# A change to a kernel

A Trainium2 kernel in Tile for eight cores. Each change is traced through the code before it is run; then its result is given, and at the end why.

## The inputs

From the reference program:

~~~python
D_MODEL = 1024
BATCH = 1
SEQ = 256
DEPTH = 2
DN_HEADS = 4
DN_DK = 128
DN_DV = 128
DN_CONV = 4
DN_CHUNK = 64
DN_WIDTH = DN_HEADS * DN_DV
POOL_WINDOWS = (2, 4, 8, 16)
POOL_GROUP = 128
POOL_WIDTH = POOL_GROUP * len(POOL_WINDOWS)
SA_HEADS = 4
SA_HEAD_DIM = 128
SA_WIDTH = SA_HEADS * SA_HEAD_DIM
IDX_HEADS = 4
IDX_DIM = 64
TOPK_MAX = 256
Q_BLOCK = 128
ROPE_THETA = 10000.0
NORM_EPS = 1e-6
N_BRANCH = 3
BRANCH_WIDTH = 512
SPLIT_SIZES = (DN_WIDTH, DN_WIDTH, DN_WIDTH, DN_WIDTH, DN_HEADS, DN_HEADS,
               POOL_WIDTH, POOL_WIDTH,
               SA_WIDTH, SA_WIDTH, SA_WIDTH, SA_WIDTH, IDX_HEADS * IDX_DIM, IDX_DIM, IDX_HEADS,
               N_BRANCH * D_MODEL)
IN_WIDTH = sum(SPLIT_SIZES)
kernel_name = 'hybrid_deltanet_pool_dsa'
_drawn_inputs = setup_float32
def setup_float32(seed: int = 0) -> dict:
    key = jax.random.key(0)
    ks = jax.random.split(key, 16)
    f32 = jnp.float32
    x = jax.random.normal(ks[0], (BATCH, SEQ, D_MODEL), f32)
    norm_g = 1.0 + 0.02 * jax.random.normal(ks[1], (DEPTH, D_MODEL), f32)
    w_in = jax.random.normal(ks[2], (DEPTH, D_MODEL, IN_WIDTH), f32) * D_MODEL ** -0.5
    gate_b = 0.02 * jax.random.normal(ks[3], (DEPTH, N_BRANCH, D_MODEL), f32)
    conv_w = jax.random.normal(ks[4], (DEPTH, DN_CONV, 3 * DN_WIDTH), f32) * DN_CONV ** -0.5
    a_log = jnp.log(jax.random.uniform(ks[5], (DEPTH, DN_HEADS), f32, minval=1.0, maxval=16.0))
    dt = jnp.exp(jax.random.uniform(ks[6], (DEPTH, DN_HEADS), f32, minval=float(np.log(1e-3)), maxval=float(np.log(1e-1))))
    dt_bias = dt + jnp.log(-jnp.expm1(-dt))
    dn_onorm = 1.0 + 0.02 * jax.random.normal(ks[7], (DEPTH, DN_DV), f32)
    pool_w = jax.random.normal(ks[8], (DEPTH, len(POOL_WINDOWS), POOL_GROUP, POOL_GROUP), f32) * POOL_GROUP ** -0.5
    pool_scale = 1.0 + 0.1 * jax.random.normal(ks[9], (DEPTH, POOL_WIDTH), f32)
    q_norm = 1.0 + 0.02 * jax.random.normal(ks[10], (DEPTH, SA_HEAD_DIM), f32)
    k_norm = 1.0 + 0.02 * jax.random.normal(ks[11], (DEPTH, SA_HEAD_DIM), f32)
    w_branch = jax.random.normal(ks[12], (DEPTH, N_BRANCH, BRANCH_WIDTH, D_MODEL), f32) * BRANCH_WIDTH ** -0.5
    w_out = jax.random.normal(ks[13], (DEPTH, D_MODEL, D_MODEL), f32) * D_MODEL ** -0.5
    return {'x': x, 'norm_g': norm_g, 'w_in': w_in, 'gate_b': gate_b, 'conv_w': conv_w,
            'a_log': a_log, 'dt_bias': dt_bias, 'dn_onorm': dn_onorm, 'pool_w': pool_w,
            'pool_scale': pool_scale, 'q_norm': q_norm, 'k_norm': k_norm,
            'w_branch': w_branch, 'w_out': w_out}
def setup_float32(seed=0):
    import zlib
    import numpy as np
    out = dict(_drawn_inputs(seed))
    spreads = {}
    factors = {'gate_b': 8.0, 'dn_onorm': 6.107, 'q_norm': 8.0, 'k_norm': 8.0}
    for name, (base, spread) in spreads.items():
        noise = np.random.default_rng([zlib.crc32(name.encode()), seed]).standard_normal(out[name].shape)
        drawn = base * np.exp(spread * noise) if base else spread * noise
        out[name] = jnp.asarray(drawn.astype(out[name].dtype))
    for name, factor in factors.items():
        out[name] = (out[name] * factor).astype(out[name].dtype)
    return out
def setup_inputs():
    return {k: jnp.asarray(v).astype(jnp.bfloat16) for k, v in setup_float32(0).items()}
~~~

## The kernel

This version passes the check below. Parts that the changes do not touch are left out, as marked.

~~~python
import numpy as np
import ml_dtypes
from concourse import mybir
import concourse.bass as bass
ACT = mybir.ActivationFunctionType
ALU = mybir.AluOpType
AX = mybir.AxisListType
F32 = mybir.dt.float32
BF = mybir.dt.bfloat16
GROUPS = [list(range(8))]
T = 256
EPS = 1e-6
NEG = -1e30
SENT = -3e38
NF = 1152
STAGES = ((1, 2), (2, 8), (8, 32), (32, 128))
def input_shard_spec():
    return {}
def make_consts():
    bf = ml_dtypes.bfloat16
    p = np.arange(128)
    c = {}
    neg = []
    for inner, outer in STAGES:
        same = (p[:, None] // outer) == (p[None] // outer)
# ... lines 26 to 28 left out
    later = p[None, :] > p[:, None]
    def rope(d):
        inv = 10000.0 ** (-np.arange(0, d, 2, dtype=np.float32) / d)
        a = np.arange(T, dtype=np.float32)[:, None] * inv.astype(np.float32)[None]
        f = lambda x: np.ascontiguousarray(x.reshape(2, 128, d // 2).transpose(1, 0, 2)).astype(np.float32)
        return np.stack([f(np.cos(a)), f(np.sin(a))], 2)
# ... lines 35 to 45 left out
def kernel(tc, ins, outs):
    nc = tc.nc
    out = outs[0]
    V, S, G, PE, SY = nc.vector, nc.scalar, nc.gpsimd, nc.tensor, nc.sync
# ... lines 50 to 53 left out
    with tc.sbuf_pool(name="keep", bufs=1) as kp, tc.sbuf_pool(name="work", bufs=2) as wp, \
            tc.psum_pool(name="ps", bufs=1) as pp:
        def bank(i, shape, dt=F32, name="p"):
            return pp.tile(shape, dt, name=name, tag=f"b{i}", bufs=1)
        cB = kp.tile([128, 5, 128], BF, name="cB")
        SY.dma_start(out=cB[:], in_=cn["cB"][:])
        identb, neg = cB[:, 0, :], cB[:, 1:5, :]
        xt = kp.tile([128, 2, 1024], BF, name="xt")
        for t in range(2):
            SY.dma_start(out=xt[:, t, :], in_=ins["x"][0, t * 128:(t + 1) * 128, :])
        grow = kp.tile([16, 128], BF, name="grow")
        S.dma_start(out=grow[:], in_=ins["norm_g"].rearrange("l (k p) -> (l k) p", p=128))
        rows = kp.tile([50, 128], BF, name="rows")
        V.memset(rows[0:18, :], 0.0)
        S.dma_start(out=rows[18:24, :], in_=ins["gate_b"][:, :, bass.ds(pid * 128, 128)].rearrange("l n p -> (l n) p"))
        S.dma_start(out=rows[24:26, :], in_=ins["pool_scale"][:, bass.ds(h * 128, 128)])
# ... lines 70 to 72 left out
        cF = kp.tile([128, NF], F32, name="cF")
        identf, id2 = cF[:, 0:128], cF[:, 0:256]
# ... lines 75 to 77 left out
        alb = kp.tile([128, 2, 2, 4], BF, name="alb")
        onehot = kp.tile([128, 4], F32, name="onehot")
        warm = kp.tile([1, 1], F32, name="warm")
        G.memset(warm[:], 0.0)
        S.activation(warm[:], warm[:], ACT.Tanh)
        onesf = kp.tile([128, 128], F32, name="onesf")
        V.memset(onesf[:], 1.0)
        onesb = kp.tile([128, 1], BF, name="onesb")
        V.memset(onesb[:], 1.0)
        mhalf = kp.tile([128, 4], F32, name="mhalf")
        V.memset(mhalf[:], -0.5)
        phalf = kp.tile([128, 4], F32, name="phalf")
        V.memset(phalf[:], 0.5)
        payB = kp.tile([128, T], BF, name="payB")
        G.memset(payB[:], 0.0)
        W = []
        for l in range(2):
            d = {}
            d["main"] = [kp.tile([128, 8, 128], BF, name=f"wm{l}_{i}") for i in range(4)]
            d["ext"] = kp.tile([128, 8, 324], BF, name=f"we{l}")
            d["u"] = kp.tile([128, 8, 128], BF, name=f"wu{l}", tag="wu")
            d["zp"] = kp.tile([128, 8, 128], BF, name=f"wz{l}", tag="wz")
            d["gate"] = [kp.tile([128, 8, 128], BF, name=f"wg{l}_{i}") for i in range(3)]
            d["br"] = kp.tile([128, 12, 128], BF, name=f"wb{l}")
            d["out"] = kp.tile([128, 8, 128], BF, name=f"wo{l}")
            d["poolw"] = kp.tile([128, 128], BF, name=f"wp{l}")
            W.append(d)
        poolm = kp.tile([128, 2, T], BF, name="poolm")
        qkn = kp.tile([128, 2, 2, 128], BF, name="qkn")
        onr = kp.tile([128, 2, 128], BF, name="onr")
        r = pid // 4
        def wload(dst, l, col, n, eng=SY):
            eng.dma_start(out=dst, in_=w_in[l, :, bass.ds(col, n)].rearrange("(k p) c -> p k c", p=128))
        def load_main(l):
            d = W[l]
            wload(d["ext"][:, :, 0:324], l, 2048 + r * 3080, 324)
            for i in (1, 2, 0, 3):
                wload(d["main"][i][:], l, i * 512 + h * 128 + r * 3080, 128)
                if l == 0 and i == 1:
                    SY.dma_start(out=cF[:], in_=cn["cF"][:])
                if l == 0 and i == 2:
                    SY.dma_start(out=alb[:, 0], in_=ins["a_log"][:, :].partition_broadcast(128))
                    SY.dma_start(out=alb[:, 1], in_=ins["dt_bias"][:, :].partition_broadcast(128))
                    SY.dma_start(out=onehot[:], in_=cn["onehot"][bass.ds(h, 1), :, :].rearrange("o p s -> p (o s)"))
                    SY.dma_start(out=qkn[:, :, 0, :], in_=ins["q_norm"][:, :].partition_broadcast(128))
                    SY.dma_start(out=qkn[:, :, 1, :], in_=ins["k_norm"][:, :].partition_broadcast(128))
                    SY.dma_start(out=onr[:], in_=ins["dn_onorm"][:, :].partition_broadcast(128))
        def load_pool(l):
            d = W[l]
            if l == 0:
                SY.dma_start(out=poolm[:], in_=cn["poolm"][bass.ds(h, 1), :, :, :].rearrange("o p s t -> p (o s) t"))
            wload(d["u"][:], l, 2056 + h * 128, 128)
            wload(d["zp"][:], l, 2568 + h * 128, 128)
            SY.dma_start(out=d["poolw"][:], in_=ins["pool_w"][l, bass.ds(h, 1), :, :].rearrange("o p c -> p (o c)"))
        def load_gates(l):
            for n in range(3):
                wload(W[l]["gate"][n][:], l, 5452 + n * 1024 + pid * 128, 128)
        def load_tail(l):
            d = W[l]
            SY.dma_start(out=d["br"][:], in_=w_br[l, :, :, bass.ds(pid * 128, 128)].rearrange("n (k p) c -> p (n k) c", p=128))
            SY.dma_start(out=d["out"][:], in_=w_out[l, :, bass.ds(pid * 128, 128)].rearrange("(k p) c -> p k c", p=128))
# ... lines 139 to 142 left out
        x_own = kp.tile([128, 2, 128], BF, name="x_own")
        SY.dma_start(out=x_own[:], in_=ins["x"][0, :, bass.ds(pid * 128, 128)].rearrange("(t p) c -> p t c", p=128))
        load_main(1)
        gk = kp.tile([128, 16], F32, name="gk")
        pgk = bank(5, [128, 16], BF, "pgk")
        PE.transpose(pgk[:], grow[:], cB[0:16, 0, 0:16])
        V.tensor_copy(gk[:], pgk[:])
        pat = "R p f -> S p R f"
        buf = lambda nm, shp, dt: kp.tile(shp, dt, name=nm)
        xhi = [kp.tile([128, 8, T], BF, name="xhi0")]
        xlo = [kp.tile([128, 8, T], BF, name="xlo0")]
        xss = buf("xss", [128, 8, 2], F32)
        ssx = [buf(f"ssx{l}", [128, 2], F32) for l in range(2)]
        wz = kp.tile([128, 512], BF, name="wzero")
        V.memset(wz[:], 0.0)
        def keep_warm(n):
            for _ in range(n):
                pw = bank(7, [128, 512], F32, "pw")
                PE.matmul(pw[:], wz[:, 0:128], wz[:], start=True, stop=True)
        keep_warm(9)
        pxT = [bank(6 + q, [128, 4, T], BF, "pxT") for q in range(2)]
        for k in range(8):
            for t in range(2):
                PE.transpose(pxT[k // 4][:, k % 4, t * 128:(t + 1) * 128], xt[:, t, k * 128:(k + 1) * 128], identb)
            if k % 3 == 2:
                S.activation(xhi[0][:, k, :], pxT[k // 4][:, k % 4, :], ACT.Copy, scale=gk[:, k:k + 1])
            else:
                V.tensor_scalar(xhi[0][:, k, :], pxT[k // 4][:, k % 4, :], gk[:, k:k + 1], None, ALU.mult)
        jk0 = kp.tile([128, 1024], BF, name="jk0")
        for t in range(2):
            S.activation(jk0[:], xt[:, t, :], ACT.Square, accum_out=ssx[0][:, t:t + 1])
            S.copy(xlo[0][:, t * 4:(t + 1) * 4, :], pxT[t][:])
        colv = kp.tile([128, 50], F32, name="colv")
        pcol = bank(4, [128, 50], BF, "pcol")
        PE.transpose(pcol[:], rows[:], cB[0:50, 0, 0:50])
        V.tensor_copy(colv[:], pcol[:])
        gb = kp.tile([128, 6], F32, name="gb")
        V.tensor_scalar(gb[:], colv[:, 18:24], 0.5, None, ALU.mult)
        psh = kp.tile([128, 2], F32, name="psh")
        V.tensor_scalar(psh[:], colv[:, 24:26], 0.5, None, ALU.mult)
        on5 = kp.tile([128, 2, 128], F32, name="on5")
        G.tensor_scalar(on5[:], onr[:], 0.5, None, ALU.mult)
        xres = kp.tile([128, T], F32, name="xres0")
        for l in range(2):
            d = W[l]
            L = f"_{l}"
            k1 = lambda nm, shp, dt: kp.tile(shp, dt, name=nm + L, tag=nm)
            xh, xl = xhi[0], xlo[0]
            rstd = k1("rstd", [128, 2], F32)
            rstdb = k1("rstdb", [128, T], F32)
            payA = k1("payA", [128, T], BF)
            yA = kp.tile([128, 8, T], BF, name=f"yA{l}", tag="yA")
            yB = kp.tile([128, 8, T], BF, name=f"yB{l}", tag="yB")
            tg = k1("tg", [128, 3, T], F32)
            def mk_rstd():
                if l == 1:
                    V.tensor_reduce(ssx[1][:], xss[:].rearrange("p k t -> p t k"), AX.X, ALU.add)
                ms = k1("ms", [128, 2], F32)
                V.tensor_scalar(ms[:], ssx[l][:], 1.0 / 1024, EPS, ALU.mult, ALU.add)
                G.tensor_tensor(rstd[:], ms[:], mhalf[:, 0:2], ALU.pow)
            def bcast_rows(ps, col):
                for t in range(2):
                    PE.matmul(ps[:, t * 128:(t + 1) * 128], col[:, t:t + 1].to_broadcast([128, 128]), identf,
                              start=True, stop=True)
            def chan(ps, wblk):
                for k in range(8):
                    PE.matmul(ps, wblk[:, k, :], xh[:, k, :], start=(k == 0), stop=(k == 7))
            def tok(ps, wsl, t, lo=False):
                n = 16 if lo else 8
                for i in range(n):
                    s_ = xh if i < 8 else xl
                    PE.matmul(ps, s_[:, i % 8, t * 128:(t + 1) * 128], wsl(i % 8), start=(i == 0), stop=(i == n - 1))
            def silu2(dst, src, shape, nm):
                th = wp.tile(shape, F32, name="th" + nm)
                S.activation(th[:], src, ACT.Tanh, scale=0.5)
                V.scalar_tensor_tensor(dst, th[:], 1.0, src, ALU.add, ALU.mult)
            def gate(n, bk, pool):
                pg = bank(bk, [128, T], F32, "pg")
                chan(pg[:], d["gate"][n])
                gz = wp.tile([128, T], F32, name="gz")
                if pool:
                    gr = wp.tile([128, T], F32, name="gr")
                    S.copy(gr[:], pg[:])
                    G.tensor_tensor(gz[:], gr[:], rstdb[:], ALU.mult)
                else:
                    V.tensor_tensor(gz[:], pg[:], rstdb[:], ALU.mult)
                S.activation(tg[:, n, :], gz[:], ACT.Tanh, bias=gb[:, l * 3 + n:l * 3 + n + 1], scale=0.5)
            def mk_cdiag(ll):
                cd = kp.tile([128, 3, 4, 128], BF, name=f"cdiag{ll}")
                for i in (1, 0, 2):
                    for j in range(4):
                        c0 = 26 + i * 8 + ll * 4 + j
                        V.tensor_scalar(cd[:, i, j, :], identb, colv[:, c0:c0 + 1], None, ALU.mult)
                return cd
            def dn():
                cdiag = cds[0] if l else mk_cdiag(0)
                xc = [k1(f"xc{i}", [128, T + 4], BF) for i in range(3)]
                for i in range(3):
                    G.memset(xc[i][:, 0:4], 0.0)
                pj = [None] * 3
                pj[1] = bank(0, [128, T], F32, "pk")
                chan(pj[1][:], d["main"][1])
                kraw = k1("kraw", [128, T], F32)
                S.copy(kraw[:], pj[1][:])
                pba = bank(6, [128, 2, 8], F32, "pba")
                for t in range(2):
                    tok(pba[:, t, :], lambda k: d["ext"][:, k, 0:8], t)
                prb = bank(7, [128, T], F32, "prb")
                bcast_rows(prb[:], rstd)
                S.copy(rstdb[:], prb[:])
                V.tensor_tensor(xc[1][:, 4:T + 4], kraw[:], prb[:], ALU.mult)
                oh = onehot[:].unsqueeze(1)
# ... lines 255 to 283 left out
                act = [k1(f"act{i}", [128, T], BF) for i in range(3)]
                def conv(i, bk):
                    pc = bank(bk, [128, T], F32, "pc")
                    for j in range(4):
                        PE.matmul(pc[:], cdiag[:, i, j, :], xc[i][:, 1 + j:1 + j + T], start=(j == 0), stop=(j == 3))
                    silu2(act[i][:], pc[:], [128, T], f"c{i}")
# ... lines 290 to 318 left out
                def ev(t, which, ps, nm):
                    o = wp.tile([128, 128], BF, name=f"{nm}{t}")
                    if (t + which) % 2 == 0:
                        S.copy(o[:], ps[:])
                    else:
                        V.tensor_copy(o[:], ps[:])
                    return o
                def inv(first):
                    pass
                E, ET = [None, None], [None, None]
                for t in range(2):
                    e0 = wp.tile([128, 128], BF, name=f"E{t}")
                    V.tensor_tensor(e0[:], identb, Lm[0][:, t, :], ALU.add)
                    ps = bank(2 + 2 * t, [128, 128], F32, "pi0")
                    PE.matmul(ps[:], identb, identb, start=True, stop=False)
                    PE.matmul(ps[:], Lm[0][:, t, :], identb, start=False, stop=True)
                    E[t], ET[t] = e0, ev(t, 0, ps, "ET")
                def proj_conv(i, b0, b1):
                    p = bank(b0, [128, T], F32, "pq")
                    chan(p[:], d["main"][i])
                    V.tensor_tensor(xc[i][:, 4:T + 4], p[:], rstdb[:], ALU.mult)
                    conv(i, b1)
# ... lines 341 to 343 left out
                ikn = k1("ikn", [128, 2], F32)
                V.tensor_scalar(ikn[:], nk[:], 1.0 / 16, None, ALU.mult)
                ik = k1("ik", [128, 2], F32)
                G.tensor_tensor(ik[:], ikn[:], phalf[:, 0:2], ALU.pow)
                b = k1("b", [128, 2, 128], BF)
                ptv = bank(0, [128, 2, 128], BF, "ptv")
                for t in range(2):
                    PE.transpose(ptv[:, t, :], act[2][:, t * 128:(t + 1) * 128], identb)
                    S.activation(b[:, t, :], ptv[:, t, :], ACT.Copy, scale=ik[:, t:t + 1])
                for n in range(1, 4):
                    N, NT, P, Q = [None] * 2, [None] * 2, [None] * 2, [None] * 2
                    for t in range(2):
# ... lines 356 to 360 left out
                    for t in range(2):
                        pa = bank(2 + 2 * t, [128, 128], F32, "pP")
                        pb = bank(3 + 2 * t, [128, 128], F32, "pQ")
                        PE.matmul(pa[:], identb, E[t][:], start=True, stop=False)
                        PE.matmul(pa[:], NT[t][:], E[t][:], start=False, stop=True)
                        PE.matmul(pb[:], identb, identb, start=True, stop=False)
                        PE.matmul(pb[:], N[t][:], NT[t][:], start=False, stop=True)
                        P[t], Q[t] = ev(t, 0, pa, "P"), ev(t, 1, pb, "Q")
                    for t in range(2):
# ... lines 370 to 376 left out
                    if n == 1:
# ... lines 378 to 392 left out
                        nq = k1("nq", [128, 2], F32)
                        V.tensor_scalar(nq[:], pnq[:], 0.25 * EPS * 128, EPS * EPS * 128, ALU.mult, ALU.add)
                        pzz = bank(0, [128, 2, 128], F32, "pzz")
                        for t in range(2):
                            tok(pzz[:, t, :], lambda k: d["main"][3][:, k, :], t)
                        zz = k1("zz", [128, 2, 128], F32)
                        for t in range(2):
                            S.activation(zz[:, t, :], pzz[:, t, :], ACT.Copy, scale=rstd[:, t:t + 1])
                        zs1 = k1("zs1", [128, 2, 128], F32)
                        silu2(zs1[:], zz[:], [128, 2, 128], "z")
                        zs = k1("zs", [128, 2, 128], F32)
                        G.tensor_tensor(zs[:], zs1[:], on5[:, l:l + 1, :].to_broadcast([128, 2, 128]), ALU.mult)
                    if n == 2:
                        ut = k1("ut", [128, 2, 128], BF)
                        pu = bank(1, [128, 2, 128], F32, "pu")
                        for t in range(2):
                            tok(pu[:, t, :], lambda k: d["u"][:, k, :], t)
                            S.activation(ut[:, t, :], pu[:, t, :], ACT.Copy, scale=rstd[:, t:t + 1])
                        ppl = bank(6, [128, T], F32, "ppl")
                        for t in range(2):
                            PE.matmul(ppl[:], ut[:, t, :], poolm[:, t, :], start=(t == 0), stop=(t == 1))
                        pld = k1("pld", [128, T], BF)
                        S.copy(pld[:], ppl[:])
                        pzp = bank(7, [128, T], F32, "pzp")
                        chan(pzp[:], d["zp"])
# ... lines 418 to 422 left out
                        PE.matmul(pmx[:], d["poolw"][:], pld[:], start=True, stop=True)
                        V.scalar_tensor_tensor(payB[:], pmx[:], psh[:, l:l + 1], zps[:], ALU.mult, ALU.mult)
                z = [k1(f"z{t}", [128, 128], BF) for t in range(2)]
                yo = k1("yo", [128, 2, 128], BF)
                so = [k1(f"so{t}", [128, 1], F32) for t in range(2)]
                ro = [k1(f"ro{t}", [128, 1], F32) for t in range(2)]
                def finish_tok(t, po, bk):
                    junk = wp.tile([128, 128], F32, name="junk")
                    S.activation(junk[:], po[:], ACT.Square, accum_out=so[t][:])
                    V.scalar_tensor_tensor(so[t][:], so[t][:], 1.0 / 128, nq[:, t:t + 1], ALU.mult, ALU.add)
                    G.tensor_tensor(ro[t][:], so[t][:], mhalf[:, 0:1], ALU.pow)
                    V.scalar_tensor_tensor(yo[:, t, :], po[:], ro[t][:], zs[:, t, :], ALU.mult, ALU.mult)
                    pt = bank(bk, [128, 128], BF, "pty")
                    PE.transpose(pt[:], yo[:, t, :], identb)
                    V.tensor_copy(payA[:, t * 128:(t + 1) * 128], pt[:])
# ... lines 438 to 450 left out
                V.tensor_copy(z[1][:], pz2[:])
                PE.matmul(po1[:], A1[:], z[1][:], start=False, stop=True)
                finish_tok(1, po1, 3)
                finish_tok(0, po0, 2)
                gate(0, 0, False)
                gate(1, 1, False)
                gate(2, 6, False)
                if l == 0:
                    cds.append(mk_cdiag(1))
            def mk_rope(ll):
                r = []
                for i in range(2):
                    c_ = kp.tile([128, 2, 4, 64], F32, name=f"rg{ll}_{i}")
                    for t in range(2):
                        G.tensor_tensor(c_[:, t], qkn[:, ll].rearrange("p i (a b) -> p (i a) b", a=2),
                                        ropea[:, t, i:i + 1, :].to_broadcast([128, 4, 64]), ALU.mult)
                    r.append(c_)
                return r
            def sa():
                if l == 0:
                    for k in range(8):
                        V.scalar_tensor_tensor(xl[:, k, :], xl[:, k, :], gk[:, k:k + 1], xh[:, k, :], ALU.mult, ALU.subtract)
                rot = [k1(f"rot{t}", [128, 6, 64], F32) for t in range(2)]
                sidx = [k1(f"sidx{t}", [128, 324], F32) for t in range(2)]
                iT = [k1(f"iT{t}", [128, 3, 128], F32) for t in range(2)]
                qkT = k1("qkT", [128, 2, T], F32)
                vt = k1("vt", [128, 2, 128], BF)
                cm, nc_ = [cm1[:, 128:256], cm1], [ncm1[:, 128:256], ncm1]
                cur = [k1(f"cur{t}", [128, 128 * (t + 1)], F32) for t in range(2)]
                pi = []
                for t in range(2):
                    pi.append(bank(t, [128, 324], F32, "pi"))
                if l:
                    for t in range(2):
                        tok(pi[t][:], lambda k: d["ext"][:, k, 0:324], t, lo=True)
                else:
                    for s_, i0 in ((xh, 0), (xl, 8)):
                        for t in range(2):
                            for k in range(8):
                                PE.matmul(pi[t][:], s_[:, k, t * 128:(t + 1) * 128], d["ext"][:, k, 0:324],
                                          start=(i0 + k == 0), stop=(i0 + k == 15))
                for t in range(2):
                    S.activation(sidx[t][:], pi[t][:], ACT.Copy, scale=rstd[:, t:t + 1])
                    xv = sidx[t][:, 0:320].rearrange("p (a i) -> p a i", i=32)
                    m1 = wp.tile([128, 10, 32], F32, name="m1")
                    m2 = wp.tile([128, 10, 32], F32, name="m2")
# ... lines 497 to 500 left out
                    v2 = m2[:].rearrange("p (a b) i -> p a b i", b=2)
                    V.tensor_tensor(rot[t][:, 0:5, 0:32], v1[:, :, 0, :], v2[:, :, 1, :], ALU.subtract)
                    V.tensor_tensor(rot[t][:, 0:5, 32:64], v1[:, :, 1, :], v2[:, :, 0, :], ALU.add)
                    V.tensor_copy(rot[t][:, 5, :], rot[t][:, 4, :])
                    pt = bank(3 + t, [128, 3, 128], F32, "pti")
                    for i in range(3):
                        PE.transpose(pt[:, i, :], rot[t][:, 2 * i:2 * i + 2, :].rearrange("p a b -> p (a b)"), identf)
                    S.copy(iT[t][:], pt[:])
                for t in range(2):
                    n = 128 * (t + 1)
                    prev = cm[t]
                    for g_ in range(2):
                        pd = bank((5, 6, 7, 0)[t * 2 + g_], [128, 2, n], F32, "pd")
                        for e in range(2):
                            hh = g_ * 2 + e
                            lo = e * 64
                            for s in range(t + 1):
                                PE.matmul(pd[:, e, s * 128:(s + 1) * 128], iT[t][lo:lo + 64, g_, :], iT[s][lo:lo + 64, 2, :],
                                          start=True, stop=True)
                            rl = wp.tile([128, n], F32, name=f"rl{t}")
                            S.activation(rl[:], pd[:, e, :], ACT.Relu)
                            V.scalar_tensor_tensor(cur[t][:], rl[:], sidx[t][:, 320 + hh:321 + hh], prev[:] if hh else prev, ALU.mult, ALU.add)
                            prev = cur[t]
                pv = bank(2, [128, 2, 128], F32, "pv")
                for tt in range(2):
                    tok(pv[:, tt, :], lambda k: d["main"][2][:, k, :], tt)
                    S.activation(vt[:, tt, :], pv[:, tt, :], ACT.Copy, scale=rstd[:, tt:tt + 1])
                m8 = [k1(f"m8{t}", [128, 8], F32) for t in range(2)]
                for rd in range(8):
                    for t in (1, 0):
                        V.max(m8[t][:], cur[t][:])
                        V.match_replace(cur[t][:], m8[t][:], cur[t][:], SENT)
                ncm = []
                for t in range(2):
                    ncm.append(k1(f"ncm{t}", [128, 128 * (t + 1)], F32))
                    V.scalar_tensor_tensor(ncm[t][:], cur[t][:], -2e38, nc_[t], ALU.is_gt, ALU.max)
                rg = rgs if l else mk_rope(0)
                for tt in range(2):
                    qk(tt, rg, qkT)
                prb = bank(2, [128, T], F32, "prb")
                bcast_rows(prb[:], rstd)
                S.copy(rstdb[:], prb[:])
                pzc = bank(2, [128, T], F32, "pzc")
                chan(pzc[:], d["main"][3])
                zr = k1("zr", [128, T], F32)
                S.copy(zr[:], pzc[:])
                zc = k1("zc", [128, T], F32)
                G.tensor_tensor(zc[:], zr[:], rstdb[:], ALU.mult)
                th = k1("thz", [128, T], F32)
                S.activation(th[:], zc[:], ACT.Tanh, scale=0.5)
                zcs = k1("zcs", [128, T], F32)
                G.tensor_tensor(zcs[:], th[:], zc[:], ALU.mult)
                G.tensor_tensor(zcs[:], zcs[:], zc[:], ALU.add)
                sc = 128.0 ** -0.5
                for t in range(2):
                    n = 128 * (t + 1)
                    pl = bank(5 + t, [128, n], F32, "pl")
                    PE.matmul(pl[:], qkT[:, 0, t * 128:(t + 1) * 128], qkT[:, 1, 0:n], start=True, stop=True)
                    lg = wp.tile([128, n], F32, name=f"lg{t}")
                    V.scalar_tensor_tensor(lg[:], ncm[t][:], NEG, pl[:], ALU.mult, ALU.add)
                    mx = wp.tile([128, 1], F32, name="mx")
                    V.tensor_reduce(mx[:], lg[:], AX.X, ALU.max)
                    V.tensor_scalar(mx[:], mx[:], -sc, None, ALU.mult)
                    pe_ = wp.tile([128, n], BF, name=f"pe{t}")
                    rs = wp.tile([128, 1], F32, name="rs")
# ... lines 566 to 568 left out
                    pT_ = wp.tile([128, 2, 128], BF, name="pTs")
# ... lines 570 to 583 left out
            def qk(t, rg, qkT):
                pq = bank((1, 3)[t], [128, 2, 128], F32, "pqk")
                for i in range(2):
                    tok(pq[:, i, :], lambda k: d["main"][i][:, k, :], t, lo=True)
                sqs = wp.tile([128, 2], F32, name="sqs")
                jk = wp.tile([128, 128], F32, name="junk")
                for i in range(2):
                    S.activation(jk[:], pq[:, i, :], ACT.Square, scale=rstd[:, t:t + 1], accum_out=sqs[:, i:i + 1])
                G.tensor_scalar(sqs[:], sqs[:], 1.0 / 128, EPS, ALU.mult, ALU.add)
                rq = wp.tile([128, 2], F32, name="rq")
                G.tensor_tensor(rq[:], sqs[:], mhalf[:, 0:2], ALU.pow)
                G.tensor_tensor(rq[:], rq[:], rstd[:, t:t + 1].to_broadcast([128, 2]), ALU.mult)
                xn = wp.tile([128, 2, 128], F32, name="xn")
                for i in range(2):
                    S.activation(xn[:, i, :], pq[:, i, :], ACT.Copy, scale=rq[:, i:i + 1])
                xv = xn[:].rearrange("p i (a b) -> p (i a) b", a=2)
                m1 = wp.tile([128, 4, 64], F32, name="n1")
                m2 = wp.tile([128, 4, 64], F32, name="n2")
                G.tensor_tensor(m1[:], xv, rg[0][:, t], ALU.mult)
                G.tensor_tensor(m2[:], xv, rg[1][:, t], ALU.mult)
                v1 = m1[:].rearrange("p (i a) b -> p i a b", a=2)
                v2 = m2[:].rearrange("p (i a) b -> p i a b", a=2)
                rt = wp.tile([128, 2, 128], F32, name="rt")
                G.tensor_tensor(rt[:, :, 0:64], v1[:, :, 0, :], v2[:, :, 1, :], ALU.subtract)
                G.tensor_tensor(rt[:, :, 64:128], v1[:, :, 1, :], v2[:, :, 0, :], ALU.add)
                pt = bank(4, [128, 2, 128], F32, "ptq")
                for i in range(2):
                    PE.transpose(pt[:, i, :], rt[:, i, :], identf)
                S.copy(qkT[:, :, t * 128:(t + 1) * 128], pt[:])
            if l == 0:
                cds, rgs = [], []
            mk_rstd()
            with tc.If(pid < 4, preferred_fallthrough_block=True, label=f"arm{l}") as cmp:
                dn()
            with cmp.Else():
                sa()
            if l == 0:
                idf2 = kp.tile([128, 128], F32, name="idf2")
                G.tensor_scalar(idf2[:], identf, 2.0, None, ALU.mult)
                gch = kp.tile([128, 1], F32, name="gch")
                V.tensor_scalar(gch[:], gk[:, bass.ds(pid + 8, 1)], 0.5, None, ALU.mult)
                for t in range(2):
                    pt = bank(6 + t, [128, 128], BF, "tpb")
                    PE.transpose(pt[:], x_own[:, t, :], identb)
                    S.copy(xres[:, t * 128:(t + 1) * 128], pt[:])
            with tc.collective(replica_groups=GROUPS, shared_outs=[yB[:], yA[:]], sems=2) as cc:
                ib = cc.remote_dma_broadcast_einops(yB[:], payB[:], remote_sem=cc.sems[0], repeat=pat)
                ia = cc.remote_dma_broadcast_einops(yA[:], payA[:], remote_sem=cc.sems[1], repeat=pat)
                cc.wait_inc(cc.sems[0], ib, acquire=[yB[:]])
                cc.wait_inc(cc.sems[1], ia, acquire=[yA[:]])
            pay_m = k1("pay_m", [128, T], BF)
            tmp = [None] * 3
            for n in (1, 0, 2):
                pm = bank(n, [128, T], F32, "pm")
# ... lines 638 to 640 left out
                tmp[n] = wp.tile([128, T], F32, name=f"tm{n}")
                V.scalar_tensor_tensor(tmp[n][:], tg[:, n, :], 1.0, pm[:], ALU.add, ALU.mult)
            macc = k1("macc", [128, T], F32)
            V.tensor_tensor(macc[:], tmp[0][:], tmp[1][:], ALU.add)
            V.tensor_tensor(pay_m[:], macc[:], tmp[2][:], ALU.add)
            mT = kp.tile([128, 8, T], BF, name=f"mT{l}", tag="mT")
            with tc.collective(replica_groups=GROUPS, shared_outs=[mT[:]], sems=1) as cc:
                im = cc.remote_dma_broadcast_einops(mT[:], pay_m[:], remote_sem=cc.sems[0], repeat=pat)
                cc.wait_inc(cc.sems[0], im, acquire=[mT[:]])
            if l == 0:
                px = bank(3, [128, T], F32, "px")
                PE.matmul(px[:], idf2[:], xres[:], start=True, stop=False)
                for k in range(8):
                    PE.matmul(px[:], d["out"][:, k, :], mT[:, k, :], start=False, stop=(k == 7))
                pay_hi = kp.tile([128, T], BF, name="pay_hi")
                V.tensor_scalar(pay_hi[:], px[:], gch[:], None, ALU.mult)
                sq = kp.tile([128, T], F32, name="sq")
                S.activation(sq[:], px[:], ACT.Square, scale=0.5)
                pss = bank(4, [128, 2], F32, "pss")
                for t in range(2):
                    PE.matmul(pss[:, t:t + 1], sq[:, t * 128:(t + 1) * 128], onesf[:, 0:1], start=True, stop=True)
                pay_lo = kp.tile([128, T], BF, name="pay_lo")
                V.scalar_tensor_tensor(pay_lo[:], px[:], gch[:], pay_hi[:], ALU.mult, ALU.subtract)
                pay_ss = kp.tile([128, 2], F32, name="pay_ss")
                V.tensor_copy(pay_ss[:], pss[:])
                xnew = kp.tile([128, T], F32, name="xres1")
                S.activation(xnew[:], px[:], ACT.Copy, scale=0.5)
                with tc.collective(replica_groups=GROUPS, shared_outs=[xhi[0][:], xss[:], xlo[0][:]], sems=3) as cc:
                    i0 = cc.remote_dma_broadcast_einops(xhi[0][:], pay_hi[:], remote_sem=cc.sems[0], repeat=pat)
                    i1 = cc.remote_dma_broadcast_einops(xss[:], pay_ss[:], remote_sem=cc.sems[1], repeat=pat)
                    i2 = cc.remote_dma_broadcast_einops(xlo[0][:], pay_lo[:], remote_sem=cc.sems[2], repeat=pat)
                    cc.wait_inc(cc.sems[0], i0, acquire=[xhi[0][:]])
                    cc.wait_inc(cc.sems[1], i1, acquire=[xss[:]])
                    cc.wait_inc(cc.sems[2], i2, acquire=[xlo[0][:]])
                marker = kp.tile([128, 8, 2], F32, name="marker")
                SY.dma_start(out=marker[:], in_=xss[:])
                load_pool(1)
                load_gates(1)
                load_tail(1)
            else:
                pay_o = kp.tile([128, 2, 128], BF, name="pay_o")
                xresT = kp.tile([128, 2, 128], F32, name="xresT")
                for t in range(2):
                    pt = bank(6 + t, [128, 128], F32, "tpx")
                    PE.transpose(pt[:], xnew[:, t * 128:(t + 1) * 128], identf)
                    S.copy(xresT[:, t, :], pt[:])
                for t in range(2):
                    px = bank(3 + t, [128, 128], F32, "px")
                    for k in range(8):
                        PE.matmul(px[:], mT[:, k, t * 128:(t + 1) * 128], d["out"][:, k, :], start=(k == 0), stop=(k == 7))
                    V.scalar_tensor_tensor(pay_o[:, t, :], px[:], 0.5, xresT[:, t, :], ALU.mult, ALU.add)
                og = kp.tile([128, 8, 256], BF, name="og")
                with tc.collective(replica_groups=GROUPS, shared_outs=[og[:]], sems=1) as cc:
# ... lines 694 to 699 left out
~~~

## The check

Each version is built for the chip and then run in the instruction-level simulator with its race detector on. The run must end, and the outputs must be finite and agree with the reference within bounds. A version can fail by a data race, a semaphore race, a deadlock, NaN or inf, wrong values, a read of memory that it has not written, or a refusal by the build. The simulator fills memory that was never written with NaN and refuses most reads of bytes that still belong to an earlier tile. Tile gives a tile its slot at its first write; tiles of one tag take their slots in the order in which the code first writes them, while other ready work may be reordered; a deadlock over slots is found when the kernel is built.

## Change 1, to the kernel above

~~~diff
--- before.py
+++ after.py
@@ -144,45 +144,48 @@
         SY.dma_start(out=x_own[:], in_=ins["x"][0, :, bass.ds(pid * 128, 128)].rearrange("(t p) c -> p t c", p=128))
         load_main(1)
         gk = kp.tile([128, 16], F32, name="gk")
-        pgk = bank(5, [128, 16], BF, "pgk")
-        PE.transpose(pgk[:], grow[:], cB[0:16, 0, 0:16])
-        V.tensor_copy(gk[:], pgk[:])
+        colv = kp.tile([128, 50], F32, name="colv")
+        gb = kp.tile([128, 6], F32, name="gb")
+        psh = kp.tile([128, 2], F32, name="psh")
+        on5 = kp.tile([128, 2, 128], F32, name="on5")
+        jk0 = kp.tile([128, 1024], BF, name="jk0")
+        wz = kp.tile([128, 512], BF, name="wzero")
+        G.memset(wz[:], 0.0)
+        idb2 = kp.tile([128, 128], BF, name="idb2")
+        G.tensor_scalar(idb2[:], identb, 2.0, None, ALU.mult)
         pat = "R p f -> S p R f"
         buf = lambda nm, shp, dt: kp.tile(shp, dt, name=nm)
         xhi = [kp.tile([128, 8, T], BF, name="xhi0")]
         xlo = [kp.tile([128, 8, T], BF, name="xlo0")]
         xss = buf("xss", [128, 8, 2], F32)
         ssx = [buf(f"ssx{l}", [128, 2], F32) for l in range(2)]
-        wz = kp.tile([128, 512], BF, name="wzero")
-        V.memset(wz[:], 0.0)
-        def keep_warm(n):
+        def keep_warm(n, bk):
+            pw = bank(bk, [128, 512], F32, "pw")
             for _ in range(n):
-                pw = bank(7, [128, 512], F32, "pw")
                 PE.matmul(pw[:], wz[:, 0:128], wz[:], start=True, stop=True)
-        keep_warm(9)
-        pxT = [bank(6 + q, [128, 4, T], BF, "pxT") for q in range(2)]
-        for k in range(8):
+        def first_x(lo):
+            keep_warm(6, 6)
+            pgk = bank(7, [128, 16], BF, "pgk")
+            PE.transpose(pgk[:], grow[:], cB[0:16, 0, 0:16])
+            V.tensor_copy(gk[:], pgk[:])
+            for k in range(8):
+                px_ = bank(k, [128, T], BF, "pxT")
+                for t in range(2):
+                    PE.transpose(px_[:, t * 128:(t + 1) * 128], xt[:, t, k * 128:(k + 1) * 128], identb)
+                if k in (1, 4, 7):
+                    V.tensor_scalar(xhi[0][:, k, :], px_[:], gk[:, k:k + 1], None, ALU.mult)
+                else:
+                    S.activation(xhi[0][:, k, :], px_[:], ACT.Copy, scale=gk[:, k:k + 1])
+                if lo:
+                    V.scalar_tensor_tensor(xlo[0][:, k, :], px_[:], gk[:, k:k + 1], xhi[0][:, k, :], ALU.mult, ALU.subtract)
             for t in range(2):
-                PE.transpose(pxT[k // 4][:, k % 4, t * 128:(t + 1) * 128], xt[:, t, k * 128:(k + 1) * 128], identb)
-            if k % 3 == 2:
-                S.activation(xhi[0][:, k, :], pxT[k // 4][:, k % 4, :], ACT.Copy, scale=gk[:, k:k + 1])
-            else:
-                V.tensor_scalar(xhi[0][:, k, :], pxT[k // 4][:, k % 4, :], gk[:, k:k + 1], None, ALU.mult)
-        jk0 = kp.tile([128, 1024], BF, name="jk0")
-        for t in range(2):
-            S.activation(jk0[:], xt[:, t, :], ACT.Square, accum_out=ssx[0][:, t:t + 1])
-            S.copy(xlo[0][:, t * 4:(t + 1) * 4, :], pxT[t][:])
-        colv = kp.tile([128, 50], F32, name="colv")
-        pcol = bank(4, [128, 50], BF, "pcol")
-        PE.transpose(pcol[:], rows[:], cB[0:50, 0, 0:50])
-        V.tensor_copy(colv[:], pcol[:])
-        gb = kp.tile([128, 6], F32, name="gb")
-        V.tensor_scalar(gb[:], colv[:, 18:24], 0.5, None, ALU.mult)
-        psh = kp.tile([128, 2], F32, name="psh")
-        V.tensor_scalar(psh[:], colv[:, 24:26], 0.5, None, ALU.mult)
-        on5 = kp.tile([128, 2, 128], F32, name="on5")
-        G.tensor_scalar(on5[:], onr[:], 0.5, None, ALU.mult)
-        xres = kp.tile([128, T], F32, name="xres0")
+                S.activation(jk0[:], xt[:, t, :], ACT.Square, accum_out=ssx[0][:, t:t + 1])
+        def columns():
+            pcol = bank(2, [128, 50], BF, "pcol")
+            PE.transpose(pcol[:], rows[:], cB[0:50, 0, 0:50])
+            V.tensor_copy(colv[:], pcol[:])
+            V.tensor_scalar(gb[:], colv[:, 18:24], 0.5, None, ALU.mult)
+            V.tensor_scalar(psh[:], colv[:, 24:26], 0.5, None, ALU.mult)
         for l in range(2):
             d = W[l]
             L = f"_{l}"
@@ -235,6 +238,13 @@
                         V.tensor_scalar(cd[:, i, j, :], identb, colv[:, c0:c0 + 1], None, ALU.mult)
                 return cd
             def dn():
+                if l == 0:
+                    first_x(False)
+                    mk_rstd()
+                    columns()
+                    G.tensor_scalar(on5[:], onr[:], 0.5, None, ALU.mult)
+                else:
+                    keep_warm(3, 6)
                 cdiag = cds[0] if l else mk_cdiag(0)
                 xc = [k1(f"xc{i}", [128, T + 4], BF) for i in range(3)]
                 for i in range(3):
@@ -349,6 +359,7 @@
                 ptv = bank(0, [128, 2, 128], BF, "ptv")
                 for t in range(2):
                     PE.transpose(ptv[:, t, :], act[2][:, t * 128:(t + 1) * 128], identb)
+                for t in range(2):
                     S.activation(b[:, t, :], ptv[:, t, :], ACT.Copy, scale=ik[:, t:t + 1])
                 for n in range(1, 4):
                     N, NT, P, Q = [None] * 2, [None] * 2, [None] * 2, [None] * 2
@@ -407,6 +418,7 @@
                         pu = bank(1, [128, 2, 128], F32, "pu")
                         for t in range(2):
                             tok(pu[:, t, :], lambda k: d["u"][:, k, :], t)
+                        for t in range(2):
                             S.activation(ut[:, t, :], pu[:, t, :], ACT.Copy, scale=rstd[:, t:t + 1])
                         ppl = bank(6, [128, T], F32, "ppl")
                         for t in range(2):
@@ -468,8 +480,10 @@
                 return r
             def sa():
                 if l == 0:
-                    for k in range(8):
-                        V.scalar_tensor_tensor(xl[:, k, :], xl[:, k, :], gk[:, k:k + 1], xh[:, k, :], ALU.mult, ALU.subtract)
+                    first_x(True)
+                    mk_rstd()
+                else:
+                    keep_warm(3, 6)
                 rot = [k1(f"rot{t}", [128, 6, 64], F32) for t in range(2)]
                 sidx = [k1(f"sidx{t}", [128, 324], F32) for t in range(2)]
                 iT = [k1(f"iT{t}", [128, 3, 128], F32) for t in range(2)]
@@ -512,18 +526,23 @@
                     for g_ in range(2):
                         pd = bank((5, 6, 7, 0)[t * 2 + g_], [128, 2, n], F32, "pd")
                         for e in range(2):
+                            lo = e * 64
+                            for s_ in range(t + 1):
+                                PE.matmul(pd[:, e, s_ * 128:(s_ + 1) * 128], iT[t][lo:lo + 64, g_, :], iT[s_][lo:lo + 64, 2, :],
+                                          start=True, stop=True)
+                        rl = wp.tile([128, 2, n], F32, name=f"rl{t}")
+                        for e in range(2):
                             hh = g_ * 2 + e
-                            lo = e * 64
-                            for s in range(t + 1):
-                                PE.matmul(pd[:, e, s * 128:(s + 1) * 128], iT[t][lo:lo + 64, g_, :], iT[s][lo:lo + 64, 2, :],
-                                          start=True, stop=True)
-                            rl = wp.tile([128, n], F32, name=f"rl{t}")
-                            S.activation(rl[:], pd[:, e, :], ACT.Relu)
-                            V.scalar_tensor_tensor(cur[t][:], rl[:], sidx[t][:, 320 + hh:321 + hh], prev[:] if hh else prev, ALU.mult, ALU.add)
+                            S.activation(rl[:, e, :], pd[:, e, :], ACT.Relu)
+                            V.scalar_tensor_tensor(cur[t][:], rl[:, e, :], sidx[t][:, 320 + hh:321 + hh], prev[:] if hh else prev, ALU.mult, ALU.add)
                             prev = cur[t]
+                rg = rgs if l else mk_rope(0)
+                for tt in range(2):
+                    qk(tt, rg, qkT)
                 pv = bank(2, [128, 2, 128], F32, "pv")
                 for tt in range(2):
                     tok(pv[:, tt, :], lambda k: d["main"][2][:, k, :], tt)
+                for tt in range(2):
                     S.activation(vt[:, tt, :], pv[:, tt, :], ACT.Copy, scale=rstd[:, tt:tt + 1])
                 m8 = [k1(f"m8{t}", [128, 8], F32) for t in range(2)]
                 for rd in range(8):
@@ -534,9 +553,8 @@
                 for t in range(2):
                     ncm.append(k1(f"ncm{t}", [128, 128 * (t + 1)], F32))
                     V.scalar_tensor_tensor(ncm[t][:], cur[t][:], -2e38, nc_[t], ALU.is_gt, ALU.max)
-                rg = rgs if l else mk_rope(0)
-                for tt in range(2):
-                    qk(tt, rg, qkT)
+                if l == 0:
+                    columns()
                 prb = bank(2, [128, T], F32, "prb")
                 bcast_rows(prb[:], rstd)
                 S.copy(rstdb[:], prb[:])
@@ -612,20 +630,16 @@
                 S.copy(qkT[:, :, t * 128:(t + 1) * 128], pt[:])
             if l == 0:
                 cds, rgs = [], []
-            mk_rstd()
+            else:
+                mk_rstd()
             with tc.If(pid < 4, preferred_fallthrough_block=True, label=f"arm{l}") as cmp:
                 dn()
             with cmp.Else():
                 sa()
             if l == 0:
-                idf2 = kp.tile([128, 128], F32, name="idf2")
-                G.tensor_scalar(idf2[:], identf, 2.0, None, ALU.mult)
                 gch = kp.tile([128, 1], F32, name="gch")
                 V.tensor_scalar(gch[:], gk[:, bass.ds(pid + 8, 1)], 0.5, None, ALU.mult)
-                for t in range(2):
-                    pt = bank(6 + t, [128, 128], BF, "tpb")
-                    PE.transpose(pt[:], x_own[:, t, :], identb)
-                    S.copy(xres[:, t * 128:(t + 1) * 128], pt[:])
+            keep_warm(4, 7)
             with tc.collective(replica_groups=GROUPS, shared_outs=[yB[:], yA[:]], sems=2) as cc:
                 ib = cc.remote_dma_broadcast_einops(yB[:], payB[:], remote_sem=cc.sems[0], repeat=pat)
                 ia = cc.remote_dma_broadcast_einops(yA[:], payA[:], remote_sem=cc.sems[1], repeat=pat)
@@ -644,27 +658,33 @@
             V.tensor_tensor(macc[:], tmp[0][:], tmp[1][:], ALU.add)
             V.tensor_tensor(pay_m[:], macc[:], tmp[2][:], ALU.add)
             mT = kp.tile([128, 8, T], BF, name=f"mT{l}", tag="mT")
+            keep_warm(4, 7)
             with tc.collective(replica_groups=GROUPS, shared_outs=[mT[:]], sems=1) as cc:
                 im = cc.remote_dma_broadcast_einops(mT[:], pay_m[:], remote_sem=cc.sems[0], repeat=pat)
                 cc.wait_inc(cc.sems[0], im, acquire=[mT[:]])
             if l == 0:
                 px = bank(3, [128, T], F32, "px")
-                PE.matmul(px[:], idf2[:], xres[:], start=True, stop=False)
+                pxt = [bank(4 + t, [128, 128], F32, "pxt") for t in range(2)]
+                for t in range(2):
+                    PE.matmul(px[:, t * 128:(t + 1) * 128], x_own[:, t, :], idb2[:], start=(t == 0), stop=False,
+                              skip_group_check=True)
+                for t in range(2):
+                    PE.matmul(pxt[t][:], idb2[:], x_own[:, t, :], start=True, stop=False)
                 for k in range(8):
-                    PE.matmul(px[:], d["out"][:, k, :], mT[:, k, :], start=False, stop=(k == 7))
+                    PE.matmul(px[:], d["out"][:, k, :], mT[:, k, :], start=False, stop=(k == 7), skip_group_check=True)
+                for t in range(2):
+                    for k in range(8):
+                        PE.matmul(pxt[t][:], mT[:, k, t * 128:(t + 1) * 128], d["out"][:, k, :], start=False, stop=(k == 7))
                 pay_hi = kp.tile([128, T], BF, name="pay_hi")
                 V.tensor_scalar(pay_hi[:], px[:], gch[:], None, ALU.mult)
-                sq = kp.tile([128, T], F32, name="sq")
-                S.activation(sq[:], px[:], ACT.Square, scale=0.5)
-                pss = bank(4, [128, 2], F32, "pss")
-                for t in range(2):
-                    PE.matmul(pss[:, t:t + 1], sq[:, t * 128:(t + 1) * 128], onesf[:, 0:1], start=True, stop=True)
+                pay_ss = kp.tile([128, 2], F32, name="pay_ss")
+                for t in range(2):
+                    S.activation(jk0[:, 0:128], pxt[t][:], ACT.Square, scale=0.5, accum_out=pay_ss[:, t:t + 1])
                 pay_lo = kp.tile([128, T], BF, name="pay_lo")
                 V.scalar_tensor_tensor(pay_lo[:], px[:], gch[:], pay_hi[:], ALU.mult, ALU.subtract)
-                pay_ss = kp.tile([128, 2], F32, name="pay_ss")
-                V.tensor_copy(pay_ss[:], pss[:])
-                xnew = kp.tile([128, T], F32, name="xres1")
-                S.activation(xnew[:], px[:], ACT.Copy, scale=0.5)
+                xresT = kp.tile([128, 2, 128], F32, name="xresT")
+                for t in range(2):
+                    S.activation(xresT[:, t, :], pxt[t][:], ACT.Copy, scale=0.5)
                 with tc.collective(replica_groups=GROUPS, shared_outs=[xhi[0][:], xss[:], xlo[0][:]], sems=3) as cc:
                     i0 = cc.remote_dma_broadcast_einops(xhi[0][:], pay_hi[:], remote_sem=cc.sems[0], repeat=pat)
                     i1 = cc.remote_dma_broadcast_einops(xss[:], pay_ss[:], remote_sem=cc.sems[1], repeat=pat)
@@ -679,11 +699,6 @@
                 load_tail(1)
             else:
                 pay_o = kp.tile([128, 2, 128], BF, name="pay_o")
-                xresT = kp.tile([128, 2, 128], F32, name="xresT")
-                for t in range(2):
-                    pt = bank(6 + t, [128, 128], F32, "tpx")
-                    PE.transpose(pt[:], xnew[:, t * 128:(t + 1) * 128], identf)
-                    S.copy(xresT[:, t, :], pt[:])
                 for t in range(2):
                     px = bank(3 + t, [128, 128], F32, "px")
                     for k in range(8):
~~~

### Trace

1. The hunks in order.
 - Setup: `colv`, `gb`, `psh`, `on5`, `jk0`, `wz` declared early. `wz` is set by G. New `idb2` [128,128] BF. `keep_warm(n, bk)` writes one tile. `first_x(lo)` uses banks 6, 7, then 0..7. `columns()` uses bank 2. `xres` is gone.
 - `dn()`: layer 0 runs `first_x(False)`, `mk_rstd()`, `columns()` and `on5`; layer 1 runs `keep_warm(3, 6)`. The `ptv` and `pu` loops are split into PE, then S.
 - `sa()`: `first_x(True)`, `mk_rstd()`; `pd` matmuls for both `e` now precede the Relus; `rl` is [128,2,n]; `qk` moves ahead of `pv`; `columns()` comes after `ncm`.
 - After the arms: `idf2` and `tpb` removed, `keep_warm(4, 7)` twice.
 - Layer 0 tail: `px` on bank 3, `pxt` on banks 4 and 5, `pay_ss` by `accum_out`, `xresT` from `pxt`; layer 1's `xresT` transposes removed.

2. Does `first_x` use its banks in a satisfiable order? `pw` takes bank 6 (512 fp32, 2 KiB). `pgk` takes bank 7 and V copies it to `gk`. Trip k=0 writes [128,256] BF in bank 0 and S reads it; k=1 is read by V; k=6 replaces `pw`, whose only accesses are the six matmuls; k=7 replaces `pgk` after the copy. No holder waits on a later bank, so the order can be met.

3. Is `xlo` the same number as before? Formerly x was copied as BF and then `xl*gk - xh` was formed. Now `V.scalar_tensor_tensor(xlo[0][:, k, :], px_[:], gk[:, k:k + 1], xhi[0][:, k, :], ...)` reads the same BF x from PSUM. One tensor input is PSUM and one is SBUF, which is legal on VectorE. For k=0 V waits for S through `xhi`.

4. Who writes `xlo` in the `dn` arm? Nobody at layer 0, but the printed readers are `tok(..., lo=True)` and `sa`'s loop over `(xl, 8)`, all in `sa`. At layer 1 the broadcast `i2` fills it before `cc.wait_inc(cc.sems[2], i2, acquire=[xlo[0][:]])`.

5. Are the moved small vectors written before use? In `dn`, `columns()` precedes `mk_cdiag(0)`, which reads `colv`, and the gates, which read `gb`. `on5` is written at layer 0 and read in the `n == 1` block. In `sa`, `columns()` stands before lines 570 to 583, which are left out. `gk`, read by `gch`, is written in both arms. `rstd` is declared outside and written by `mk_rstd()` in both arms at layer 0, and before the branch at layer 1.

6. Does the `px` accumulation survive two starts in one bank? Only t=0 has `start=True`, which clears the written bits of bank 3. The t=1 matmul finds columns 128..255 clear and overwrites, as the Trainium skill's PSUM page states for a matmul without `first_mm`. Then k=0..7 add over all 256 columns. `x_own[:, t, :].T @ idb2` is 2x with channels on partitions. The residual matches the old `idf2` product, since doubling a bf16 value is exact.

7. Are `pxt`, `pay_ss` and `xresT` equivalent? `pxt[t] = idb2.T @ x_own[:, t]` plus `mT.T @ out` puts tokens on partitions, in separate banks 4 and 5. Square with scale 0.5 and `accum_out` over 128 channels gives the per-token sum that `pss` gave. `xresT` is 0.5 of it, [128,2,128], and the Python name lives into layer 1, where `pay_o` reads it. `jk0` is rewritten by S only.

8. Space: `rl` grows 512 B for t=0 and 1024 B for t=1, times two slots, 3072 B; `idb2` adds 256 B. Removed are `idf2` 512, `xres0` 1024, `xres1` 1024 and `sq` 1024, together 3584 B. The total shrinks by 256 B.

9. Does the early `qk` block? It takes bank 1 after `pi[1]` is read into `sidx`, bank 3 after `pti` is read into `iT`, and bank 4 likewise. `pv`, `pcol`, `prb` and `pzc` follow on bank 2, each evacuated by S or V. No cycle appears.

10. What did the split of the `pd` loop change? Old t=0, g_=0: matmul from `iT[0][0:64, 0, :]` into `pd[:, 0, 0:128]`, Relu on S from that bank, then matmul from `iT[0][64:128, 0, :]` into `pd[:, 1, 0:128]`. S's access to bank 5 stood between the two PE writes, and Tile serializes a same-bank pair on two engines, so the second PE write waited for the Relu, which had waited for the first.
 New: the `e` loop issues both matmuls with nothing between. Operand partitions 0..63 and 64..127 place them at row tiles 0 and 64. Both write all 128 partitions of bank 5. For t=1, g_=1, bank 0 gets e=0 s=0, s=1 from row 0, then e=1 s=0, s=1 from row 64.

11. Could PE's queue order close that? The Trainium skill's TensorE page says tiles in distinct row groups run concurrently, starts about 4 ns apart, completing in order. Its PSUM page says different row tiles must not access one bank at the same time, that software must synchronize them, and that the chip raises `PSUM_COLLISION` or gives wrong sums. Disjoint columns do not help, since the conflict is by bank and quadrant. Tile gives two TensorE instructions queue order only and excludes row tiles from that protection. No semaphore, bank change or intervening engine access separates e=0 from e=1. The pair e=1 of one `g_` and e=0 of the next is harmless: the banks differ (5, 6, 7, 0).

12. The split `ptv` and `pu` loops use full 128-row operands, one row tile, so the same regrouping is safe there. `keep_warm` writes one tile from full rows, also safe.

13. Weighing: the arithmetic, first writes, tags and space close. What remains is the `pd` loop, where two row tiles write one bank with no order, in every `sa` arm at layer 0. The expected failure is a PSUM bank conflict reported there; the doubt is whether the detector treats these two K=64 fp32 matmuls as concurrent.

Verdict before the run: it fails with a data race (chance of passing: 32 in 100).

### Result

The version failed with a data race.

~~~text
concourse.bass_interp.WorkerRaceCondition: Worker process crashed during simulation: 5 (exit code 1), 6 (exit code 1), 7 (exit code 1), 8 (exit code 1)
Worker 5 raised bass_rust.PsumBankConflict: PSUM bank conflict (core 4): PE WRITE(pd_901) and the earlier PE WRITE(pd_901) both use PSUM bank 7, partitions 0-31, and nothing orders them: the earlier instruction is PE instruction #162 and engine PE is only synchronized with PE instructions through #143. PSUM collision: two Tensor Engine matmuls from different row tiles (stationary operands at SBUF partitions 0 and 64, tiling mode 64x128) write the same PSUM bank quadrant (partitions 0-127 and 0-127) without ordering. The PE array runs different row tiles of one tiling mode concurrently; on trn2 [cut]
Prior Instruction I-902 :  PE Matmult wait:S[Activation_88]>=16 out=[dt.float32@pd_901_set:[[256, 128], [1, 128]]] in=[dt.float32@iT0_0_835_set+256:[[384, 64], [1, 128]], dt.float32@iT0_0_835_set:[[384, 64], [1, 128]]] start_tensor_calc=True stop_tensor_calc=True tile_size=(64, 128) tile_position=(0, 0)  layer=timed_kernel
Current Instruction I-903 :  PE Matmult out=[dt.float32@pd_901_set+128:[[256, 128], [1, 128]]] in=[dt.float32@iT0_0_835_set+24832:[[384, 64], [1, 128]], dt.float32@iT0_0_835_set+24576:[[384, 64], [1, 128]]] start_tensor_calc=True stop_tensor_calc=True tile_size=(64, 128) tile_position=(64, 0)  update:S[PE_88]++1 layer=timed_kernel
Prior Instruction Traceback:
File "kernel.py", line 638, in kernel
sa()
File "kernel.py", line 531, in sa
PE.matmul(pd[:, e, s_ * 128:(s_ + 1) * 128], iT[t][lo:lo + 64, g_, :], iT[s_][lo:lo + 64, 2, :],
F
~~~

## Trying a fix

Steps 10 and 11 found this. Instructions #902 and #903 are e=0 and e=1 of t=0, g_=0: both write `pd_901`, from row tiles 0 and 64. The message's bank 7 is the physical place of tag `b5`. Here each row tile of a pair gets its own bank.

~~~diff
--- before.py
+++ after.py
@@ -525,14 +525,14 @@
                     prev = cm[t]
                     for g_ in range(2):
-                        pd = bank((5, 6, 7, 0)[t * 2 + g_], [128, 2, n], F32, "pd")
+                        pd = [bank((5, 6, 7, 0)[g_ * 2 + e], [128, n], F32, "pd") for e in range(2)]
                         for e in range(2):
                             lo = e * 64
                             for s_ in range(t + 1):
-                                PE.matmul(pd[:, e, s_ * 128:(s_ + 1) * 128], iT[t][lo:lo + 64, g_, :], iT[s_][lo:lo + 64, 2, :],
+                                PE.matmul(pd[e][:, s_ * 128:(s_ + 1) * 128], iT[t][lo:lo + 64, g_, :], iT[s_][lo:lo + 64, 2, :],
                                           start=True, stop=True)
                         rl = wp.tile([128, 2, n], F32, name=f"rl{t}")
                         for e in range(2):
                             hh = g_ * 2 + e
-                            S.activation(rl[:, e, :], pd[:, e, :], ACT.Relu)
+                            S.activation(rl[:, e, :], pd[e][:], ACT.Relu)
                             V.scalar_tensor_tensor(cur[t][:], rl[:, e, :], sidx[t][:, 320 + hh:321 + hh], prev[:] if hh else prev, ALU.mult, ALU.add)
                             prev = cur[t]
~~~

Among `pd` tiles, tags `b5` and `b7` now take only row tile 0, `b6` and `b0` only row tile 64. At t=1 each tag returns, but its new tile waits for the Relu of the t=0 tile, so no cycle over slots appears. Both matmuls of a pair still precede the Relus, and no memory is added. The remaining risk is a second fault behind this one, in the parts that the stopped run did not reach, such as the new `px` and `pxt` sums. Chance of passing: 80 in 100.

The patched version passed the check.

The run confirms that separate banks for the two row tiles clear the conflict and that the rest of change 1 passes the check; no hunk was tested alone, and the patched version was not run on a chip. It cures the fault. Given up: `pd` at t=1 reuses `b5` and `b6` for g_=0 and `b7` and `b0` for g_=1, and each tile waits for a Relu of t=0; in change 1 only t=0 used `b5` and `b6`, and only t=1 used `b7` and `b0`. Restoring the Relu between the pair would also order it. Correction: "#902 and #903" are I-902 and I-903.

## Why change 1 failed

The rule that decides stands in the message and on the Trainium skill's PSUM page: different row tiles of one tiling mode may not write one bank quadrant unordered. Before the change, `S.activation(rl[:], pd[:, e, :], ACT.Relu)` between the two writes gave that order.

A chip is harmed: the PSUM page measures error 1004 at four or more fp32 columns, and here there are 128. This kernel on a chip: not run.

The trace in hindsight. The forecast was right, and steps 10 and 11 decide the case and hold. Recounted, step 8 holds: 3072 + 256 - 3584 = -256 B. Step 4 is loose: `i2` stands in layer 0's tail, and `cc.wait_inc` executes nothing by itself; layer 1's reads of `xlo` wait for the count because `xlo` is in `acquire=`. Steps 1 and 12 leave out the split `pv` loop, whose operands also span all 128 rows, so it is as safe as `ptv` and `pu`. Step 13 places the fault in the arms "at layer 0", but the same loop also runs at layer 1. Its doubt, whether two K=64 fp32 matmuls count as concurrent, is settled for the checker, which raised the conflict. Step 5's use of `columns()` before the omitted lines 570 to 583 rests on left-out code. The patched version keeps the other hunks, so in the simulator those closures held.

To carry over. When matmuls are regrouped so that an evacuation no longer stands between them, check the start partitions of their operands. Matmuls from different row tiles of one tiling mode, such as K=64 halves at partitions 0 and 64, that write the same quadrants of one PSUM bank need separate banks or an ordering between them.
